# A change to a kernel

A Trainium2 kernel in raw Bass. Each change is traced through the code before it is run; then its result is given, and at the end why.

## The inputs

From the reference program:

~~~python
D_MODEL = 1024
BATCH = 1
SEQ = 512
DEPTH = 1
CHUNK = 64
N_META = 16
Q_BLOCK = 128
EPS = 1e-6
ROPE_THETA = 10000.0
CONV_W = 256
CONV_K = 3
MLA_HEADS = 8
QK_NOPE = 64
QK_ROPE = 32
QK_HEAD = QK_NOPE + QK_ROPE
V_HEAD = 64
MLA_W = MLA_HEADS * V_HEAD
Q_RANK = 256
KV_RANK = 128
RET_HEADS = 4
RET_HEAD = 64
RET_W = RET_HEADS * RET_HEAD
D_MIX = CONV_W + MLA_W + RET_W
IN_SPLITS = (CONV_W, CONV_W, CONV_W, CONV_W, Q_RANK, KV_RANK, QK_ROPE, MLA_W, RET_W, RET_W, RET_W, RET_W)
D_IN = int(np.sum(IN_SPLITS))
IN_OFFSETS = tuple(int(o) for o in np.cumsum(IN_SPLITS)[:-1])
MEM_LEN = 256
GLA_HEADS = 4
GLA_DK = D_MODEL // 8
GLA_DV = D_MODEL // 4
GLA_GATE_RANK = 16
GLA_GATE_TEMP = 16.0
GLA_CHUNK = 64
DSA_HEADS = 8
DSA_KV_HEADS = 2
DSA_HEAD_DIM = 128
IDX_HEADS = 8
IDX_DIM = 64
IDX_TOPK_MAX = 256
MEM_HEADS = 4
MEM_HEAD_DIM = D_MODEL // 4
N_GROUPS = 4
EXPERTS_PER_GROUP = 4
N_EXPERTS = N_GROUPS * EXPERTS_PER_GROUP
EXPERT_TOPK = 2
D_EXPERT = D_MODEL // 4
def setup_inputs(seed=0):
    out = dict(first_inputs(seed))
    for name, value in second_inputs(seed + 1).items():
        if name != "x":
            out[name + "_2"] = value
    return out
def setup_inputs(seed=0):
    import zlib
    import numpy as np
    out = dict(_drawn_inputs(seed))
    spreads = {}
    factors = {'conv_b': 3.946,
     'q_a_norm': 5.877,
     'kv_a_norm': 3.555,
     'q_norm': 8.0,
     'k_norm': 4.273,
     'g_mem_2': 6.32,
     'gla_norm_2': 31.957,
     'dsa_q_norm_2': 28.918,
     'dsa_k_norm_2': 26.239,
     'idx_k_norm_2': 14.692,
     'mem_q_norm_2': 8.0,
     'mem_k_norm_2': 7.805,
     'b_r1_2': 61.921,
     'b_r2_2': 56.877,
     'b_gla_a2_2': 3.387,
     'g_ffn_2': 8.0}
    for name, (base, spread) in spreads.items():
        noise = np.random.default_rng([zlib.crc32(name.encode()), seed]).standard_normal(out[name].shape)
        drawn = base * np.exp(spread * noise) if base else spread * noise
        out[name] = jnp.asarray(drawn.astype(out[name].dtype))
    for name, factor in factors.items():
        out[name] = (out[name] * factor).astype(out[name].dtype)
    return out
~~~

## The kernel

This version passes the check below. Parts that the changes do not touch are left out, as marked.

~~~python
from contextlib import ExitStack
import numpy as np
import concourse.bass as bass
from concourse import mybir
F32 = mybir.dt.float32
F32R = mybir.dt.float32r
ALU = mybir.AluOpType
ACTF = mybir.ActivationFunctionType
X = mybir.AxisListType.X
P = 128
D = 1024
KC = D // P
# ... lines 13 to 15 left out
L = SEQ + N_META
EPS = 1e-6
CHUNK = 64
QKN, QKR, VH = 64, 32, 64
QKH = QKN + QKR
MLA_H = 8
RET_H, RET_D = 4, 64
MEM = 256
GLA_H, GLA_DV = 4, 256
# ... lines 25 to 28 left out
N_EXP = 16
# ... lines 30 to 54 left out
    def done(self, *keys):
        self.count[self.section] += 1
        for key in keys:
            assert key not in self.at, key
            self.at[key] = (self.section, self.count[self.section])
        return self.sems[self.section], 1
    def after(self, *key):
        section, value = self.known.get(key, (self.section, 1)) if not self.ends else self.known[key]
        return self.sems[section], value
def weight_items(w):
    items = {}
    def add(name, src, cols, chunks=KC, per=2):
        n = sum(b - a for a, b in cols)
        units = []
        for k0 in range(0, chunks, per):
            pieces, at = [], 0
            for a, b in cols:
# ... lines 72 to 76 left out
    add("conv_a", w_in, [(C_CX, C_CC)])
# ... lines 78 to 82 left out
    add("mla_z", w_in, [(C_MZ, C_RQ)])
# ... lines 84 to 132 left out
BY_FEATURE = ("conv_a", "conv_b", "latent", "mla_z", "gla_q", "gla_k", "idx_q")
META_ROW = ("w_ukv0", "w_ukv1")
META_COLS = {"ret_qk": slice(256, 512), "ret_vz": slice(0, 256)}
META_BLOCKS = {"conv_a": 2, "conv_b": 2, "latent": 1}
def n_units(name):
    if name.startswith("w_ukv"):
        return 1
    return 1 if name.startswith("w_uq") else KC // 2
def banks_of(name):
    n = {"latent": 3, "mem_kv0": 2, "mem_kv1": 2, "mem_kv2": 2, "mem_kv3": 2}.get(name, NT)
    return list(range(n + (name in META_ROW))) + ["meta"] * (name in META_BLOCKS or name in META_COLS)
def item(*names):
    steps = []
    for name in names:
        if name in SMALL:
            steps += [("small", name)]
        else:
            steps += [("part", name, u, b) for u in range(n_units(name)) for b in banks_of(name)]
    return steps
def mla_order():
    pairs, turns = MLA_H // 2, MLA_H // 2 * NT
    fill = item("ret_qk", "ret_vz")
    fill = [fill[i:i + 2] for i in range(0, len(fill), 2)]
    fill[-1] += [("ret_start",)]
    fill += [[(p, h)] for h in range(RET_H) for p in ("ret_transposes", "ret_scores", "ret_values")]
    tail = item("w_out0")
    fill += [tail[0:2], tail[2:4]]
    def take():
        return fill.pop(0) if fill else []
    order = [("mla_transposes", 0), ("mla_transposes", 1)]
# ... lines 163 to 181 left out
    while fill:
# ... lines 183 to 185 left out
def spread(these, those):
    out, n = [], 0
    for i, step in enumerate(these):
        out += [step]
        while n < len(those) * (i + 1) // len(these):
            out += [those[n]]
            n += 1
    return out
def make_order():
    order = [("constants",), ("norm", "h")] + [("turn_h", k) for k in range(2)]
    for u in range(KC // 2 - 1):
        order += [("turn_h", 2 * u + 2), ("turn_h", 2 * u + 3)] + [("part", "latent", u, b) for b in range(3)]
    order += [("turn_h", "meta")] + [("part", "latent", KC // 2 - 1, b) for b in range(3)]
    order += [("part", "latent", u, "meta") for u in range(KC // 2)] + [("latent_sums",)] + item("k_rope")
    order += item("w_uq0", "w_uq1", "w_ukv0", "w_ukv1")
    order += [("mla_sums",)] + item("conv_a") + [("mla_norm", 0), ("mla_norm", 1)] + item("conv_b") + [("conv",)]
    order += [("mla_norm", t) for t in range(2, NT + 1)] + item("mla_z")
    last = item("w_out1")
    order += mla_order() + last[:4] + [("norm_scale", "mem")] + last[4:12] + [("norm", "mem")] + last[12:]
    fill = item("mem_kv0", "mem_kv1")
    order += fill[:4] + [("norm_scale", "h2")] + fill[4:] + [("norm", "h2")] + item("mem_kv2", "mem_kv3")
    order += [("section", "gla")] + item("small2", "gla_q", "gla_k")
# ... lines 208 to 214 stand in the diff
    scores = [("idx_scores", t, h) for t in range(1, NT) for h in range(IDX_H)]
    order += spread(scores, item("dsa_kv")) + [("dsa_scale", "k")]
# ... lines 217 to 224 stand in the diff
        steps += [[("dsa_values", j - 3)] * (j >= 3) + [("dsa_turn", j - 2)] * (2 <= j < n + 2) + [("dsa_scores", j)] * (j < n)]
    order += [x for s in spread(steps, [[p] for p in item("w_o00", "gate01", "w_o01")]) for x in s]
    gates, turns = item("gate10"), item("mem_q1")
    order += gates[:4] + [("mix_dsa",), ("mem_squares",), ("mem_scale", "k")] + gates[4:] + [("mem_prepare", "k")]
    order += item("mem_q0") + [("mem_scale", "q0")] + turns[:4] + [("mem_prepare", "q0")] + turns[4:] + [("mem_scale", "q1")]
    fill = item("w_o10", "gate11", "w_o11")
    order += fill[:2] + [("mem_prepare", "q1")]
    n = NT * MEM_H
    steps = []
    for j in range(n + 3):
        steps += [[("mem_values", j - 3)] * (j >= 3) + [("mem_turn", j - 2)] * (2 <= j < n + 2) + [("mem_scores", j)] * (j < n)]
    order += [x for s in spread(steps, [[p] for p in fill[2:]]) for x in s]
    fill = item("gate20")
    order += fill[:2] + [("mix_mem",)] + fill[2:] + item("w_o20", "gate21", "w_o21")
    order += [("mix", "merged"), ("section", "experts")]
    first = item("w_out20")
# ... lines 241 to 256 left out
def program(nc, w, out, known):
    order = make_order()
    items = weight_items(w)
    units, first_unit = [], {}
    for step in order:
        if step[0] == "small" or (step[0] == "part" and step[2] == step[3] == 0):
            first_unit[step[1]] = len(units)
# ... lines 264 to 270 left out
    with ExitStack() as ctx:
# ... lines 272 to 277 left out
        ps = ctx.enter_context(nc.psum_tensor("ps", [P, 8, 512], F32))
# ... lines 279 to 298 left out
        meta = sb("meta", [N_META, D], 97)
# ... lines 300 to 366 left out
        g_ki = sb("g_ki", [P, 2, SEQ], 94)
# ... lines 368 to 461 left out
        PE = Progress(nc, ctx, "tensor", sections, known)
        ACT = Progress(nc, ctx, "scalar", sections, known)
        DVE = Progress(nc, ctx, "vector", sections, known)
# ... lines 465 to 484 left out
        HEAD_STATS = {("dsa", "q0"): (0, 16), ("dsa", "q1"): (16, 32), ("dsa", "k"): (32, 40),
                      ("mem", "k"): (40, 48), ("mem", "q0"): (48, 56), ("mem", "q1"): (56, 64)}
# ... lines 487 to 506 left out
                    eng.dma_start(g_rows[row:row + n, :], src.rearrange("(c p) -> c p", p=P)).then_inc(gains_in[part], 16)
        def load_flags(eng, name):
            registers = [eng.alloc_register(f"{name}_active{i}") for i in range(16)]
            eng.wait_ge(*DVE.after("flags"))
            eng.load(registers, flags[0:1, 0:16])
            return registers
        def split_slot(g):
            if g < expert_unit:
                n = (g - (g > router_unit)) % SPLIT_SLOTS
                return w_hi[:, n, :], w_lo[:, n, :]
            i = (g - expert_unit) % E_SLOTS
            if i < 8:
                hi, lo = (w_hi, w_lo) if i < 4 else (more_hi, more_lo)
                return hi[:, i % 4, :], lo[:, i % 4, :]
            if i < 10:
                return far_hi[:, i - 8, :], far_lo[:, i - 8, :]
            both = gap_w if i == 10 else end_w
# ... lines 524 to 529 stand in the diff
        def slot_free(g):
            if g < expert_unit:
                before = g - (g > router_unit) - SPLIT_SLOTS
                return ("unit", before + (before >= router_unit)) if before >= 0 else None
            i = g - expert_unit
            if i >= E_SLOTS:
                return "unit", g - E_SLOTS
            return ("unit", expert_unit - 1) if i < 4 else ("routed", NT - 1) if i < 8 else ("resorted", KC - 1)
        y_hi = mix_hi[:, :, :].rearrange("p (t a) n -> p t (a n)", t=NT)
        y_lo = mix_lo[:, :, :].rearrange("p (t a) n -> p t (a n)", t=NT)
        def norm_dest(name):
            return (mem_hi, 0) if name == "mem" else (act_hi, N_META)
        def norm_lo(name):
            return mem_lo
        def MIX_NEEDS(tag, c, t):
            return DVE.after("go", c // 4, t, c // 2 % 2) if tag == "gla" else DVE.after("merged", 2, c // 4, t)
        def NORM_NEEDS(name, i):
            return [(DVE, ("x", "w_out1", i))] if name == "h2" else []
        def ITEM_NEEDS(name, u=0):
            if name == "latent":
                return [(DVE, ("lo", "h", 2 * u + 1))]
            if name in ("conv_a", "conv_b", "k_rope", "mla_z", "ret_qk", "ret_vz"):
                return [(DVE, ("lo", "h", KC - 1)), (DVE, ("meta_lo", "h"))]
            if name.startswith("w_uq"):
                return [(DVE, ("cq_lo", 1))]
            if name.startswith("w_ukv"):
                return [(DVE, ("ckv_lo", "meta"))]
            if name in ("w_out0", "w_out1"):
                return [(DVE, ("mix_lo", 2 * u + i) if u else ("conv_lo", i)) for i in range(2)]
            if name.startswith(("small2", "gla", "gate", "idx", "dsa", "mem_q")):
                return [(DVE, ("lo", "h2", KC - 1))]
            if name.startswith("mem_kv"):
                return [(DVE, ("lo", "mem", KC - 1))]
            if name.startswith("w_o0"):
                return [(DVE, ("mix_lo", "gla", KC - 1))]
            if name.startswith("w_o1"):
                return [(DVE, ("mix_lo", "dsa", KC - 1))]
            if name.startswith("w_out2"):
                return [(DVE, ("mix_lo", "merged", KC - 1))]
# ... lines 569 to 574 stand in the diff
                return [(ACT, ("cx", "meta"))] if b == "meta" else [(ACT, ("cx", b) if b < 2 else ("cb", b - 2))]
            if name == "conv_b":
                return [(DVE, ("cu", "meta"))] if b == "meta" else [(DVE, ("cu", b)) if b < 2 else (ACT, ("cz", b - 2))]
            if name == "latent":
                return [(DVE, ("ckv_lo", "meta"))] if b == "meta" else [(DVE, ("cq_lo", b) if b < 2 else ("ckv_lo",))]
            if name == "k_rope":
                return [(ACT, ("kr",))]
            if name.startswith("w_uq"):
                return [(ACT, ("q_raw", n, b))]
            if name.startswith("w_ukv"):
                return [(DVE, ("v_raw", n, b))]
            if name == "mla_z":
                return [(ACT, ("z_mla", b))]
            if name == "ret_qk":
                return [(DVE, ("rope_r", b, 3))]
            if name == "ret_vz":
# ... lines 591 to 613 left out
            if name.startswith("mem_kv"):
                return [(ACT, ("mkv", n, b))]
# ... lines 616 to 620 left out
        def _(sp):
# ... lines 622 to 625 left out
            for g, (chunks, n, pieces) in enumerate(units):
# ... lines 627 to 643 left out
                if g == first_unit["mem_kv1"] + 2:
# ... lines 645 to 647 left out
                if g == first_unit["w_out20"]:
# ... lines 649 to 664 left out
        def _(pool):
# ... lines 666 to 669 left out
            fill = [0]
            def split_low(upto):
                for g in range(fill[0], upto):
# ... lines 673 to 682 left out
                fill[0] = max(fill[0], upto)
# ... lines 684 to 693 left out
            for step, *a in order:
# ... lines 695 to 700 left out
                elif step == "small":
                    split_low(min(expert_unit, first_unit[a[0]] + 3))
                elif step == "part" and a[2] == 0:
                    split_low(min(expert_unit, first_unit[a[0]] + (4 if a[0] == "w_out21" else a[1] + 3)))
# ... lines 705 to 713 left out
        def _(pe):
            readers = {b: [] for b in range(8)}
            def claim(bank, *who):
                for engine, key in readers[bank]:
                    pe.wait_ge(*engine.after(*key))
                readers[bank] = list(who)
            def product(dst, l_hi, l_lo, r_hi, r_lo, start, stop, skip=False):
                pe.matmul(dst, l_hi, r_hi, start=start, stop=False, skip_group_check=skip)
                pe.matmul(dst, l_hi, r_lo, start=False, stop=False, skip_group_check=skip)
                return pe.matmul(dst, l_lo, r_hi, start=False, stop=stop, skip_group_check=skip)
            def small_item(name):
                (chunks, n, _), = items[name]
                g = first_unit[name]
# ... lines 727 to 730 left out
                wh, wl = [x[:, 0:KC * n].rearrange("p (k n) -> p k n", n=n) for x in split_slot(g)]
# ... lines 732 to 734 left out
                for k in range(KC):
                    mm = product(ps[0:n, 5, :], wh[:, k, :], wl[:, k, :], act_hi[:, k, N_META:L], act_lo[:, k, N_META:L],
                                 k == 0, k == KC - 1)
                if meta:
                    for k in range(KC):
                        mm = product(ps[0:n, 6, 0:N_META], wh[:, k, :], wl[:, k, :], act_hi[:, k, 0:N_META],
                                     act_lo[:, k, 0:N_META], k == 0, k == KC - 1)
                mm.then_inc(*PE.done(("unit", g), ("small", name)))
                pe.wait_ge(*ACT.after("small", name))
                claim(5, *item_readers(name, 0))
# ... lines 745 to 758 left out
            def part(name, u, b):
                g = first_unit[name] + u
                chunks, n, _ = items[name][u]
                last_u = n_units(name) - 1
                last_b = banks_of(name)[-1]
                a_hi, a_lo, off = operand(name)
                if b == 0:
                    if u == 0 or name in ("w_out0", "w_out1", "latent"):
                        for key in ITEM_NEEDS(name, u):
                            pe.wait_ge(*key[0].after(*key[1]))
                    pe.wait_ge(*low_by(g).after("w_lo", g))
                wh, wl = [x[:, 0:len(chunks) * n].rearrange("p (k n) -> p k n", n=n) for x in split_slot(g)]
                if name in META_COLS and b == "meta":
                    claim(4, (DVE, ("meta_add", name, u)))
                    cols = META_COLS[name]
                    for j, k in enumerate(chunks):
                        mm = product(ps[0:N_META, 4, 0:256], a_hi[:, k, 0:N_META], a_lo[:, k, 0:N_META], wh[:, j, cols],
# ... lines 776 to 783 stand in the diff
                        for j, k in enumerate(chunks):
                            at = P * (i + (2 if name == "latent" else 0))
                            cols = slice(at, at + P)
                            mm = product(ps[:, 4, N_META * i:N_META * (i + 1)], wh[:, j, cols], wl[:, j, cols],
                                         a_hi[:, k, 0:N_META], a_lo[:, k, 0:N_META],
                                         u == 0 and j == 0 and i == 0, u == last_u and j == len(chunks) - 1, skip=True)
                else:
                    for j, k in enumerate(chunks):
                        first = u == 0 and j == 0
# ... lines 793 to 803 stand in the diff
                    mm.then_inc(*PE.done(*keys))
            def norm(name, at=None):
                tiles = NORM_TILES[name]
                full = [t for t in tiles if t[2] == P]
                for k in range(KC) if at is None else [at] if at != "meta" else []:
                    bank = 4 + k % 4
                    claim(bank, (DVE, ("lo", name, k)))
                    for i, (_, scaled, _) in enumerate(full):
                        pe.wait_ge(*DVE.after("scaled", name, i))
                        tr = pe.transpose(ps[:, bank, P * i:P * i + P], scaled[:, P * k:P * k + P], ident[:, :])
                    tr.then_inc(*PE.done(("T", name, k)))
                if at == "meta":
                    claim(3, (DVE, ("meta_t", name)))
                    pe.wait_ge(*DVE.after("scaled", name, len(full)))
                    for k in range(KC):
                        tr = pe.transpose(ps[:, 3, N_META * k:N_META * (k + 1)], tiles[-1][1][:, P * k:P * k + P],
# ... lines 820 to 857 left out
            def mla_values(m):
# ... lines 859 to 864 left out
                dst = [ps[VH * i:VH * i + VH, 7, P * t:P * t + P] for i in range(2)]
                cols = [slice(VH * (2 * p + i), VH * (2 * p + i + 1)) for i in range(2)]
                for i in range(2):
                    pe.matmul(dst[i], v_sb[0:N_META, NT, cols[i]], probT_m[:, i, :], start=True, stop=False)
                for b in range(t + 1):
                    for i in range(2):
                        mm = pe.matmul(dst[i], v_sb[:, b, cols[i]], probT[:, i, P * b:P * b + P], start=False, stop=(b == t))
                mm.then_inc(*PE.done(("O", "mla", m)))
# ... lines 873 to 894 left out
            def ret_values(h):
# ... lines 896 to 900 left out
                for t in range(NT):
                    dst = ps[:, 0, RET_D * t:RET_D * (t + 1)]
                    pe.matmul(dst, sd_m[:, P * t:P * t + P], rv[0:N_META, NT, RET_D * h:RET_D * (h + 1)], start=True, stop=False)
                    for b in range(t + 1):
                        pe.wait_ge(*DVE.after("sd", h, b))
                        mm = pe.matmul(dst, sd[:, b, P * t:P * t + P], rv[:, b, RET_D * h:RET_D * (h + 1)],
                                       start=False, stop=(b == t))
                mm.then_inc(*PE.done(("rO", h)))
# ... lines 909 to 913 left out
                tr.then_inc(*PE.done(("low_t",)))
            def gla_decays(h):
                if h == 0:
                    pe.wait_ge(gla_in, 32)
                    pe.wait_ge(*ACT.after("low_t"))
                claim(7, (ACT, ("g_z", h)))
                pe.matmul(ps[:, 7, :], w_a2[:, P * h:P * h + P], low_t[:, :], start=True,
                          stop=True).then_inc(*PE.done(("g_z", h)))
            def gla_states(h):
                s = h % 2
                if h == 0:
                    for t in range(NT):
                        pe.wait_ge(*ACT.after("gv", 0, t))
                        pe.wait_ge(*ACT.after("gv", 1, t))
                claim(6, (ACT, ("g_keT", h)))
                pe.wait_ge(*DVE.after("g_ke", h))
                for t in range(NT):
                    tr = pe.transpose(ps[:, 6, P * t:P * t + P], g_ke[:, s, P * t:P * t + P], ident[:, :])
                tr.then_inc(*PE.done(("g_keT", h)))
                claim(7, (DVE, ("g_att", h)))
                for t in range(NT):
                    mm = pe.matmul(ps[:, 7, P * t:P * t + P], g_ki[:, s, P * t:P * t + P], g_qd[:, s, P * t:P * t + P],
                                   start=True, stop=True)
                mm.then_inc(*PE.done(("g_att", h)))
                pe.wait_ge(*ACT.after("g_keT", h))
                for pair in ((0, 2), (1, 3), (4, 6), (5,)):
                    bank = state_bank(pair[0])[0]
                    claim(bank, (DVE, ("g_state", h, pair[-1])))
                    for n in pair:
                        rows = slice(CHUNK * (n % 2), CHUNK * (n % 2) + CHUNK)
                        mm = pe.matmul(ps[:, bank, state_bank(n)[1]], g_keT[rows, s, P * (n // 2):P * (n // 2) + P],
                                       gv[rows, n // 2, GLA_DV * h:GLA_DV * (h + 1)], start=True, stop=True)
                    mm.then_inc(*PE.done(("g_upd", h, bank)))
            def gla_values(h):
                s = h % 2
                pe.wait_ge(*DVE.after("g_att", h))
                for t in range(NT):
                    bank = 4 + t % 2
# ... lines 952 to 958 left out
                    for half in range(2):
# ... lines 960 to 964 left out
                        mm = pe.matmul(ps[rows, bank, 0:GLA_DV], g_qd[:, s, CHUNK * n:CHUNK * (n + 1)], state[:, n, :],
                                       start=False, stop=True)
                    mm.then_inc(*PE.done(("g_o", h, t)))
# ... lines 968 to 999 left out
            def dsa_prepare(part):
# ... lines 1001 to 1021 left out
            def dsa_values(j):
# ... lines 1023 to 1027 left out
                for b in range(t + 1):
                    mm = pe.matmul(ps[:, 7, P * t:P * t + P], dv[:, b, P * g:P * g + P], d_probT[:, j % 2, P * b:P * b + P],
                                   start=(b == 0), stop=(b == t))
                mm.then_inc(*PE.done(("d_O", j)))
# ... lines 1032 to 1040 left out
            def mem_scores(j):
                h, t = divmod(j, NT)
                claim(4, (ACT, ("m_exp", j)))
                for c in range(2):
                    mm = pe.matmul(ps[:, 4, 0:MEM], mqT[:, 2 * h + c, P * t:P * t + P], mkT[:, 2 * h + c, :],
                                   start=(c == 0), stop=(c == 1))
                mm.then_inc(*PE.done(("m_S", j)))
# ... lines 1048 to 1053 left out
            def mem_values(j):
                h, t = divmod(j, NT)
                pe.wait_ge(*ACT.after("m_PT", j))
                for c in range(2):
# ... lines 1058 to 1060 left out
                    for b in range(2):
                        mm = pe.matmul(ps[:, bank, P * t:P * t + P], mv[:, b, 2 * P * h + P * c:2 * P * h + P * (c + 1)],
                                       m_probT[:, j % 2, P * b:P * b + P], start=(b == 0), stop=(b == 1))
                mm.then_inc(*PE.done(("m_O", j)))
# ... lines 1065 to 1073 left out
            def router(t):
# ... lines 1075 to 1078 left out
                for k in range(KC):
# ... lines 1080 to 1082 left out
                    mm = pe.matmul(ps[:, t, 0:20], act_lo[:, k, rows], router_w[:, k, 0:20], start=False, stop=(k == KC - 1),
                                   skip_group_check=True)
                mm.then_inc(*PE.done(("routed", t)))
# ... lines 1086 to 1093 left out
            def combine_sorted():
                pe.wait_ge(*DVE.after("combine"))
                claim(6, (DVE, ("combine_s",)))
                for s in range(NT):
                    for t in range(NT):
                        mm = pe.matmul(ps[:, 6, (N_EXP + 1) * s:(N_EXP + 1) * (s + 1)], perm[:, t, P * s:P * s + P].bitcast(F32),
                                       combine[:, t, :], start=(t == 0), stop=(t == NT - 1), skip_group_check=True)
                mm.then_inc(*PE.done(("combine_s",)))
            def resort():
# ... lines 1103 to 1105 left out
                for k in range(KC):
                    claim(k, (DVE, ("s_lo", k)))
                    for t in range(NT):
                        for i, x in enumerate((xs_hi, xs_lo)):
                            mm = pe.matmul(ps[:, k, :], x[:, t, P * k:P * k + P], perm[:, t, :], start=(t + i == 0),
                                           stop=(t == NT - 1 and i == 1))
                    mm.then_inc(*PE.done(("resorted", k)))
# ... lines 1113 to 1116 left out
            def down(v):
# ... lines 1118 to 1124 left out
                for n in range(2):
                    wh, wl = split_slot(g0 + n)
                    for c in range(2):
                        mm = product(ps[:, b0 + n, :], hid_hi[:, s, P * c:P * c + P], hid_lo[:, s, P * c:P * c + P],
                                     wh[:, 512 * c:512 * c + 512], wl[:, 512 * c:512 * c + 512], c == 0, c == 1)
                done = PE.done(("down", v), *([("unit", g0 + i) for i in range(2)] if s == NT - 1 else []))
                mm.then_inc(*done)
# ... lines 1132 to 1139 left out
            def visit(v):
# ... lines 1141 to 1143 left out
                with pe.If_ne(flag(v), 0):
                    claim(bank, (ACT, ("e_silu", v)), (DVE, ("hid", v)))
                    for k in range(KC):
# ... lines 1147 to 1150 left out
                        wh, wl = [x[:, 512 * (k % 2):512 * (k % 2) + 512] for x in split_slot(g0 + k // 2)]
                        rows = slice(P * s, P * s + P)
                        mm = product(ps[:, bank, :], mix_hi[:, k, rows], mix_lo[:, k, rows], wh, wl, k == 0, k == KC - 1)
                    done = PE.done(("up", v), *([("unit", g0 + i) for i in range(4)] if s == NT - 1 else []))
                    mm.then_inc(*done)
# ... lines 1156 to 1165 left out
            def unsort():
# ... lines 1167 to 1172 left out
                for t in range(NT):
                    for n in range(2):
                        bank = (2 + 2 * t + n) % 8
                        claim(bank, (DVE, ("x", LAST, t)))
                        for s in range(NT):
# ... lines 1178 to 1181 left out
                            mm = pe.matmul(ps[:, bank, :], p, y_lo[:, s, 512 * n:512 * n + 512], start=False, stop=(s == NT - 1))
                        mm.then_inc(*PE.done(("unsorted", t, n)))
# ... lines 1184 to 1205 left out
            for step, *a in order:
# ... lines 1207 to 1240 left out
                elif step == "gla_decays":
                    gla_decays(*a)
# ... lines 1243 to 1252 left out
                elif step == "dsa_prepare":
                    dsa_prepare(*a)
# ... lines 1255 to 1289 left out
        def _(act):
            fill = [0]
            def split_high(upto):
                for g in range(fill[0], upto):
                    if g == router_unit:
                        continue
                    chunks, n, _ = units[g]
                    a = len(chunks) * n
                    act.wait_ge(w_landed[raw_at(g)], landed[g])
                    if slot_free(g):
                        act.wait_ge(*PE.after(*slot_free(g)))
                    nc.scalar.activation(split_slot(g)[0][:, 0:a], raw_slot(g)[:, 0:a], ACTF.Copy).then_inc(*ACT.done(("w_hi", g)))
                fill[0] = max(fill[0], upto)
# ... lines 1303 to 1323 left out
            def norm(name):
# ... lines 1325 to 1329 left out
                if name == "h":
                    split_high(3)
# ... lines 1332 to 1353 left out
            def evict(name, b):
                n = int(name[-1]) if name[-1].isdigit() else 0
                rows = N_META if b == NT else P
                if name == "conv_a":
# ... lines 1358 to 1389 left out
                elif name.startswith("w_ukv"):
                    act.wait_ge(*PE.after("acc", name, b))
                    src = ps[0:rows, b, :].rearrange("p (h n) -> p h n", h=4)
                    dst = k_sb[0:rows, b, 384 * n:384 * n + 384].rearrange("p (h n) -> p h n", h=4)
                    nc.scalar.activation(dst[:, :, 0:QKN], src[:, :, 0:QKN], ACTF.Copy,
                                         scale=ss[0:rows, 2, NT + b:NT + b + 1]).then_inc(*ACT.done(("k_raw", n, b)))
                elif name == "mla_z":
# ... lines 1397 to 1404 left out
                elif name in ("gla_q", "gla_k"):
                    dst = gq if name == "gla_q" else gk
                    act.wait_ge(*PE.after("acc", name, b))
                    nc.scalar.activation(dst[:, b, :], ps[:, b, :], ACTF.Copy).then_inc(*ACT.done((name, b)))
# ... lines 1409 to 1423 left out
                elif name.startswith(("dsa_q", "mem_q")):
# ... lines 1425 to 1431 left out
                    else:
                        act.wait_ge(*DVE.after(tag + "k_ss", 2 + i))
                    sq2 = d_sq if tag == "d" else m_sq
                    nc.scalar.activation(sq2[:, i % 2, :], ps[:, b, :], ACTF.Square).then_inc(*ACT.done((tag + "q_sq", i)))
                    dst = dq[:, b, 512 * n:512 * n + 512] if tag == "d" else mq[:, b, :]
                    nc.scalar.activation(dst, ps[:, b, :], ACTF.Copy).then_inc(*ACT.done(("dq" if tag == "d" else "mq", n, b)))
                elif name == "dsa_kv":
                    act.wait_ge(*PE.after("acc", name, b))
                    if b >= 2:
                        act.wait_ge(*DVE.after("dk_ss", b - 2))
                    nc.scalar.activation(d_sq[:, b % 2, 0:256], ps[:, b, 0:256], ACTF.Square).then_inc(*ACT.done(("dk_sq", b)))
                    nc.scalar.activation(dk[:, b, :], ps[:, b, 0:256], ACTF.Copy).then_inc(*ACT.done(("dk", b)))
                    nc.scalar.activation(dv[:, b, :], ps[:, b, 256:512], ACTF.Copy).then_inc(*ACT.done(("dv", b)))
                elif name.startswith("mem_kv"):
                    act.wait_ge(*PE.after("acc", name, b))
                    if (n, b) == (0, 0):
# ... lines 1448 to 1454 stand in the diff
                    nc.scalar.activation(mix_hi[:, k, :], ps[:, k, :], ACTF.Copy,
                                         scale=col("g_ffn_2", k)).then_inc(*ACT.done(("s_hi", k)))
            def visit(v):
                act.wait_ge(*PE.after("up", v))
                if v:
                    act.wait_ge(*ACT.after("e_silu", v - 1))
                    act.wait_ge(*DVE.after("hid", v - 1))
                else:
                    act.wait_ge(*DVE.after("combine_s"))
                nc.scalar.activation(e_silu[:, :], ps[:, v % NT, 0:D_EXP], ACTF.Silu,
                                     scale=combine_s[:, v % NT, N_EXP:N_EXP + 1]).then_inc(*ACT.done(("e_silu", v)))
            def unsort():
                for s in range(NT):
                    act.wait_ge(*PE.after("permT", s))
                    nc.scalar.activation(permT[:, s, :], ps[:, s % 2, :], ACTF.Copy).then_inc(*ACT.done(("permT", s)))
                for s in range(NT):
# ... lines 1471 to 1475 left out
            def gla_decays(h):
# ... lines 1477 to 1495 left out
                nc.scalar.activation(g_ki[:, s, :], gab[:, :], ACTF.Exp, scale=-k).then_inc(*ACT.done(("g_e2", h)))
# ... lines 1497 to 1534 left out
            def head_transposed(tag, c, dst, n, gain):
                act.wait_ge(*PE.after(tag, c))
                nc.scalar.activation(dst, ps[:, 4 + c % 4, 0:n], ACTF.Copy, scale=gain).then_inc(*ACT.done((tag, c)))
            def dsa_scale(part):
                a, b = HEAD_STATS["dsa", part]
                rsqrt_start(("dsa", part), (ss[:, 3, a:b], ss[:, 4, a:b]))
            def dsa_prepare(part):
# ... lines 1542 to 1635 left out
                if section == "gla":
                    act.dma_start(w_a2[:, :], w["w_gla_a2_2"][0]).then_inc(gla_in, 16)
                    act.dma_start(scan_mask[:, :], w["c_scan"]).then_inc(gla_in, 16)
                elif section == "experts":
                    act.dma_start(r_bias[:, 0:4], w["b_r1_2"][0].partition_broadcast(P)).then_inc(route_in, 16)
                    act.dma_start(r_bias[:, 4:20], w["b_r2_2"][0].partition_broadcast(P)).then_inc(route_in, 16)
                    act.dma_start(iota[:, :], w["c_iota"].partition_broadcast(P)).then_inc(sort_in, 16)
                    act.dma_start(before_t[:, :], w["c_before"]).then_inc(sort_in, 16)
            def mla_sums():
                act.wait_ge(*PE.after("T", "h", KC - 1))
                act.wait_ge(*PE.after("T", "h", "meta"))
                act.dma_start(mla_mask[:, :], w["c_mla_mask"]).then_inc(mask_in, 16)
                for i, (kind, t) in enumerate(HEAD_TILES):
                    rows = P if t < NT else N_META
                    x = q_sb if kind == "q" else k_sb
                    act.wait_ge(*(ACT.after("q_raw", 1, t) if kind == "q" else DVE.after("kr_in", t)))
# ... lines 1652 to 1657 stand in the diff
                if h >= 2:
                    act.wait_ge(*PE.after(*last_scores(tag, h - 2)))
                nc.scalar.activation(dst[0:width, h % 2, :], ps[0:width, bank, :], ACTF.Copy).then_inc(*ACT.done(("qT", tag, h)))
            def mla_scores(j):
                n = P * (turn_of(j)[1] + 1)
                act.wait_ge(*DVE.after("nmax", "mla", j))
                x = prob[:, j % 3, 0:N_META + n]
                nc.scalar.activation(x, x, ACTF.Exp, bias=sm[:, 1, j:j + 1], scale=mla_scale(j),
                                     accum_out=sm[:, 2, j:j + 1]).then_inc(*ACT.done(("exp", "mla", j)))
            def mla_turn(j):
                n = P * (turn_of(j)[1] + 1)
                act.wait_ge(*PE.after("PT", "mla", j))
                if j >= 2:
                    act.wait_ge(*PE.after("O", "mla", j // 2 - 1))
                nc.scalar.activation(probT[:, j % 2, 0:n], ps[:, 6, 0:n], ACTF.Copy).then_inc(*ACT.done(("PT", "mla", j)))
            def ret_start():
# ... lines 1674 to 1702 left out
            steps = {"mla_sums": mla_sums, "mla_scores": mla_scores, "mla_turn": mla_turn, "ret_start": ret_start,
                     "ret_values": ret_values, "ret_norm": ret_norm, "mix_mla": mix_mla, "mix_ret": mix_ret, "gla_low": gla_low, "gla_decays": gla_decays,
                     "gla_states": gla_states, "gla_values": gla_values, "mix": mix, "idx_key": idx_key, "idx_norm": idx_norm,
                     "idx_scores": idx_scores, "dsa_prepare": dsa_prepare, "dsa_scale": dsa_scale, "dsa_scores": dsa_scores,
# ... lines 1707 to 1711 left out
            for step, *a in order:
                if step == "part" and a[0].startswith("gate") and a[1] == a[2] == 0:
                    b, n = int(a[0][4]), int(a[0][5])
                    if b:
                        act.wait_ge(*DVE.after("gate_sum", b - 1, n, NT - 1))
                    else:
                        act.wait_ge(*PE.after("rel", NT - 1, IDX_H - 1))
                    c = D * b + 512 * n
                    act.dma_start(gate_bias[:, n, :], w["b_gate_2"][0, c:c + 512].partition_broadcast(P)).then_inc(bias_in[n], 16)
                if step == "small":
                    split_high(min(expert_unit, first_unit[a[0]] + 3))
                    small(*a)
                elif step == "part":
                    if a[2] == 0:
                        split_high(min(expert_unit, first_unit[a[0]] + (4 if a[0] == "w_out21" else a[1] + 3)))
                    if a[1] == n_units(a[0]) - 1:
                        evict(a[0], a[2])
                elif step == "norm":
                    norm(*a)
# ... lines 1731 to 1736 stand in the diff
                elif step == "latent_sums":
                    rsqrt_start(("lat",), (ss[:, 1, 0:9], ss[:, 2, 0:9]))
                elif step == "weights":
                    split_high(min(len(units), expert_unit + a[0]))
                elif step == "router_weights":
                    act.wait_ge(*DVE.after("r_scaled"))
                    nc.scalar.activation(router_w[:, :, 0:20], raw_slot(router_unit)[:, 0:20 * KC].rearrange("p (k n) -> p k n", n=20),
                                         ACTF.Copy).then_inc(*ACT.done(("w_hi", router_unit)))
                elif step == "ffn_tile":
                    ffn_tile(*a)
                elif step == "resort":
                    resort()
                elif step == "mla_transposes":
                    q_transposed("mla", a[0], QKH, qT, 6)
                elif step == "ret_transposes":
                    q_transposed("ret", a[0], RET_D, rqT, 0)
                elif step == "gla_rstd":
# ... lines 1754 to 1761 left out
        def _(dve):
# ... lines 1763 to 1823 left out
            def evict(name, b):
# ... lines 1825 to 1844 left out
                elif name.startswith("w_ukv"):
                    dve.wait_ge(*ACT.after("k_raw", n, b))
                    src = ps[0:rows, b, :].rearrange("p (h n) -> p h n", h=4)
                    dst = v_sb[0:rows, b, 256 * n:256 * n + 256].rearrange("p (h n) -> p h n", h=4)
                    dve.tensor_scalar(dst, src[:, :, QKN:P], ss[0:rows, 2, NT + b:NT + b + 1], None,
# ... lines 1850 to 1906 left out
            def meta_add(name, u):
                dst = rqk[0:N_META, NT, 256:512] if name == "ret_qk" else rv[0:N_META, NT, :]
                src = ps[0:N_META, 4, 0:256]
                dve.wait_ge(*PE.after("meta_acc", name, u))
                if u == 0:
                    dve.tensor_copy(dst, src).then_inc(*DVE.done(("meta_add", name, u)))
                else:
                    dve.wait_ge(*DVE.after("meta_add", name, u - 1))
                    dve.tensor_tensor(dst, src, dst, ALU.add).then_inc(*DVE.done(("meta_add", name, u)))
                if name == "ret_qk" and u == KC // 2 - 1:
                    dve.wait_ge(*DVE.after("meta_add", name, u))
                    x3 = dst.rearrange("p (h n) -> p h n", h=RET_H)
# ... lines 1919 to 1955 left out
            def gla_decays(h):
# ... lines 1957 to 1978 left out
                dve.tensor_tensor(g_ki[:, s, :], gk[:, h, :], g_ki[:, s, :], ALU.mult).then_inc(*DVE.done(("g_ki", h)))
            def gla_states(h):
# ... lines 1981 to 1984 left out
                for n in range(7):
                    bank, cols = state_bank(n)
# ... lines 1987 to 1989 left out
                    upd = ps[:, bank, cols]
# ... lines 1991 to 1997 left out
            def gla_rstd(n):
# ... lines 1999 to 2052 left out
            def dsa_scale(part):
# ... lines 2054 to 2074 left out
            def softmax_step(tag, j, count, largest, probs, scale):
# ... lines 2076 to 2080 left out
                if j < count:
                    dve.wait_ge(*DVE.after(tag + "_max", j))
                    if j == 0:
                        dve.wait_ge(*DVE.after(tag + "q_scale", "q1"))
# ... lines 2085 to 2248 left out
            def mem_low(upto):
                for g in range(mem_fill[0], upto):
                    if low_by(g) is DVE:
                        hi, lo = split_slot(g)
                        dve.wait_ge(*ACT.after("w_hi", g))
                        dve.tensor_tensor(lo, raw_slot(g), hi.bitcast(F32),
                                          ALU.subtract).then_inc(*DVE.done(("w_lo", g)))
                mem_fill[0] = max(mem_fill[0], upto)
            def split_low(upto):
                for g in range(fill[0], upto):
# ... lines 2259 to 2263 left out
                fill[0] = max(fill[0], upto)
# ... lines 2265 to 2276 left out
            def conv():
# ... lines 2278 to 2341 left out
            def k_transposed(tag, h, width, dst, bank):
# ... lines 2343 to 2345 left out
                dve.tensor_copy(dst[0:width, h % 2, :],
# ... lines 2347 to 2401 left out
                    dve.tensor_tensor(y_ret[:, t, :], y_ret[:, t, :], z_ret[:, t, :], ALU.mult).then_inc(*DVE.done(("y_ret", t)))
            def mix_mla():
                for c in range(4):
                    dve.wait_ge(*ACT.after("mix_hi", 2 + c))
                    low_part(("mix_lo", 2 + c), mix_lo[:, 2 + c, :], z_mla[:, c, :], mix_hi[:, 2 + c, :])
            def mix_ret():
                for c in range(4, 6):
                    dve.wait_ge(*ACT.after("mix_hi", 2 + c))
                    low_part(("mix_lo", 2 + c), mix_lo[:, 2 + c, :], ps[:, 6 + c % 2, :], mix_hi[:, 2 + c, :], col("ret_norm"))
            steps = {"router_weights": router_weights, "ffn_tile": ffn_tile, "router": router, "top_round": top_round, "norm": norm, "norm_scale": norm_scale, "conv": conv, "latent_sums": latent_sums, "mla_sums": mla_sums,
                     "mla_norm": mla_norm, "mla_scores": mla_scores, "mla_turn": mla_turn, "mla_values": mla_values,
                     "ret_scores": ret_scores, "mla_prob": mla_prob, "ret_norm": ret_norm, "mix_mla": mix_mla, "mix_ret": mix_ret, "gla_decays": gla_decays,
                     "gla_states": gla_states, "gla_rstd": gla_rstd, "mix": mix, "idx_norm": idx_norm,
                     "idx_scores": idx_scores, "dsa_scale": dsa_scale, "dsa_scores": dsa_scores,
                     "mix_dsa": mix_dsa, "mem_scale": mem_scale, "mem_scores": mem_scores,
                     "mix_mem": mix_mem, "mem_squares": mem_squares, "route": route, "sort": sort, "visit": visit, "finish": finish,
# ... lines 2418 to 2425 stand in the diff
                    dve.tensor_copy(gains[:, :], ps[:, 7, 0:64]).then_inc(*DVE.done(("gains",)))
                    dve.wait_ge(*DVE.after("gains"))
# ... lines 2428 to 2433 stand in the diff
                        evict(a[0], a[2])
                elif step == "weights":
                    split_low(min(len(units), expert_unit + a[0]))
                elif step == "resort":
                    resort()
                elif step == "combine_s":
                    combine_sorted()
                    active = load_flags(dve, "dve")
                elif step == "mla_transposes":
                    k_transposed("mla", a[0], QKH, kT, 4)
                elif step == "ret_transposes":
                    k_transposed("ret", a[0], RET_D, rkT, 1)
                elif step == "dsa_turn":
                    if a[0] == NT * DSA_H - 1:
                        dsa_scores(a[0] + 1)
                elif step == "mem_turn":
# ... lines 2450 to 2458 left out
def constants():
# ... lines 2460 to 2479 left out
    mm = np.arange(N_META)[:, None]
    decay_m = np.stack([np.exp(g * (c + N_META - mm)) for g in log_g]) * RET_D ** -0.5
# ... lines 2482 to 2511 left out
~~~

## The check

Each version is built for the chip and then run in the instruction-level simulator with its race detector on. The run must end, and the outputs must be finite and agree with the reference within bounds. A version can fail by a data race, a semaphore race, a deadlock, NaN or inf, wrong values, a read of memory that it has not written, or a refusal by the build. The simulator fills memory that was never written with NaN and refuses most reads of bytes that still belong to an earlier tile.

## Change 1, to the kernel above

~~~diff
--- before.py
+++ after.py
@@ -208,7 +208,7 @@
     order += [("gla_low",), ("gla_decays", 0)] + item("gla_v0") + [("gla_decays", 1)] + item("gla_v1")
     fill = item("gla_g0")
     order += [x for h in (0, 1) for x in (("gla_states", h), ("gla_values", h))]
-    order += fill[:4] + [("gla_decays", 2)] + fill[4:8] + [("gla_rstd", 0)] + fill[8:12] + [("gla_decays", 3)] + fill[12:]
+    order += [("gla_decays", 2)] + fill[:8] + [("gla_decays", 3), ("gla_rstd", 0)] + fill[8:]
     order += [x for h in (2, 3) for x in (("gla_states", h), ("gla_values", h))]
     fill = item("gla_g1")
     order += fill[:4] + [("gla_rstd", 1)] + fill[4:8] + [("idx_norm",)] + fill[8:] + [("idx_key",)] + item("idx_q") + [("mix", "gla"), ("section", "dsa")]
@@ -217,8 +217,8 @@
     rounds = [("top_round", t, i) for t in range(1, NT) for i in range(TOPK // 8)]
     dense = item("dsa_q0") + [("dsa_prepare", "k"), ("dsa_scale", "q0")] + item("dsa_q1")
     gates = item("gate00")
-    dense += [("dsa_prepare", "q0"), ("dsa_scale", "q1")] + gates[:12]
-    order += spread(dense, rounds) + [("dsa_prepare", "q1")] + gates[12:]
+    dense += [("dsa_prepare", "q0")] + gates[:4]
+    order += spread(dense, rounds) + [("dsa_scale", "q1")] + gates[4:12] + [("dsa_prepare", "q1")] + gates[12:]
     n = NT * DSA_H
     steps = []
     for j in range(n + 3):
@@ -524,6 +524,8 @@
             return both[:, 0, :], both[:, 1, :]
         mem_end = first_unit["mem_kv3"] + n_units("mem_kv3")
         def low_by(g):
+            if first_unit["mla_z"] <= g < first_unit["mla_z"] + n_units("mla_z"):
+                return DVE
             if first_unit["mem_kv0"] <= g < mem_end:
                 return DVE if (g - first_unit["mem_kv0"]) % 2 else POOL
             return DVE if g == router_unit or g >= expert_unit and (g - expert_unit) % E_UNITS >= 4 else POOL
@@ -569,6 +571,8 @@
             if name.startswith("w_o2"):
                 return [(DVE, ("mix_lo", "mem", KC - 1))]
             raise KeyError(name)
+        def bank_at(name, b):
+            return b + 2 if name in ("mem_kv1", "mem_kv3") else b
         def item_readers(name, b):
             n = int(name[-1]) if name[-1].isdigit() else 0
             if name == "conv_a":
@@ -776,8 +780,9 @@
                                      wl[:, j, cols], j == 0, j == len(chunks) - 1)
                     mm.then_inc(*PE.done(("unit", g), ("meta_acc", name, u)))
                     return
+                at_bank = 4 if b == "meta" else bank_at(name, b)
                 if u == 0:
-                    claim(4 if b == "meta" else b, *item_readers(name, b))
+                    claim(at_bank, *item_readers(name, b))
                 if b == "meta":
                     pe.wait_ge(*DVE.after("meta_lo", "h"))
                     for i in range(META_BLOCKS[name]):
@@ -793,11 +798,11 @@
                         last = u == last_u and j == len(chunks) - 1
                         if name in BY_FEATURE:
                             cols = slice(P * b, P * b + P)
-                            mm = product(ps[:, b, :], wh[:, j, cols], wl[:, j, cols],
+                            mm = product(ps[:, at_bank, :], wh[:, j, cols], wl[:, j, cols],
                                          a_hi[:, k, off:off + SEQ], a_lo[:, k, off:off + SEQ], first, last)
                         else:
                             rows = slice(off + P * b, off + P * b + P) if b < NT else slice(0, P)
-                            mm = product(ps[:, b, 0:n], a_hi[:, k, rows], a_lo[:, k, rows], wh[:, j, :], wl[:, j, :],
+                            mm = product(ps[:, at_bank, 0:n], a_hi[:, k, rows], a_lo[:, k, rows], wh[:, j, :], wl[:, j, :],
                                          first, last)
                 keys = [("unit", g)] * (b == last_b) + [("acc", name, b)] * (u == last_u)
                 if keys:
@@ -1448,7 +1453,7 @@
                         act.wait_ge(x_away, 16 * NT)
                         act.wait_ge(*DVE.after("scaled", "h2", NT - 1))
                     dst = (mk if n < 2 else mv)[:, b, 512 * (n % 2):512 * (n % 2) + 512]
-                    nc.scalar.activation(dst, ps[:, b, :], ACTF.Copy).then_inc(*ACT.done(("mkv", n, b)))
+                    nc.scalar.activation(dst, ps[:, bank_at(name, b), :], ACTF.Copy).then_inc(*ACT.done(("mkv", n, b)))
             def resort():
                 for k in range(KC):
                     act.wait_ge(*PE.after("resorted", k))
@@ -1652,6 +1657,8 @@
                     if i >= 2:
                         act.wait_ge(*DVE.after("hss", *HEAD_TILES[i - 2]))
                     nc.scalar.activation(sq[0:rows, i % 2, :], x[0:rows, t, :], ACTF.Square).then_inc(*ACT.done(("hsq", kind, t)))
+                    if i == 5:
+                        split_high(first_unit["conv_a"] + 3)
                 rsqrt_start(("head",), (ss[:, 3, 0:72], ss[:, 4, 0:72]))
             def q_transposed(tag, h, width, dst, bank):
                 act.wait_ge(*PE.after("qT", tag, h))
@@ -1731,6 +1738,7 @@
                 elif step == "norm_scale":
                     norm_scale(*a)
                 elif step == "conv":
+                    split_high(first_unit["mla_z"] + 3)
                     for b in range(2):
                         act.wait_ge(*DVE.after("cy", b))
                         nc.scalar.activation(mix_hi[:, b, :], cy[:, b, :], ACTF.Copy).then_inc(*ACT.done(("conv_hi", b)))
@@ -2418,8 +2426,10 @@
                      "unsort": unsort}
             active = []
             fill = [expert_unit]
-            mem_fill = [first_unit["mem_kv0"]]
+            mem_fill = [first_unit["mla_z"]]
             for step, *a in order:
+                if step == "conv":
+                    mem_low(first_unit["mla_z"] + 2)
                 if step == "constants":
                     dve.memset(ss[:, 0:3, 0:NT + 1], 1.0).then_inc(*DVE.done(("ss0", "h")))
                     dve.wait_ge(*PE.after("gains"))
@@ -2428,6 +2438,8 @@
                 elif step == "part":
                     if a[0].startswith("mem_kv") and a[2] == 0:
                         mem_low(min(mem_end, first_unit[a[0]] + a[1] + 3))
+                    if a[0] == "mla_z" and a[2] == 0:
+                        mem_low(first_unit[a[0]] + min(n_units(a[0]), a[1] + 3))
                     if a[0] in META_COLS and a[2] == "meta":
                         meta_add(*a[0:2])
                     elif a[1] == n_units(a[0]) - 1:
~~~

### Trace

1. The diff, hunk by hunk.
 - `gla_decays 2/3` and `gla_rstd 0` move around `gla_g0` (PE bank 7, slot buffers `g_ki`, `g_qd`, `g_ke`, scratch `gab`).
 - `dsa_scale q1` and `gates[4:12]` leave the spread list and follow the top rounds.
 - `low_by` gives the four `mla_z` units to DVE.
 - `bank_at` sends `mem_kv1` and `mem_kv3` to banks 2 and 3. `part` claims and writes `at_bank`, and ACT's evict reads `bank_at`.
 - ACT gains `split_high(conv_a + 3)` at `i == 5` of `mla_sums`, and `split_high(mla_z + 3)` at `conv`.
 - DVE's `mem_fill` starts at `mla_z`. `mem_low` runs at `conv` (to mla_z+2) and at each `mla_z` u with bank 0.

2. `mla_order` comes after the new gla region's predecessors and is unchanged, so the gla order comes first. Before: 4 parts, decays 2, 4 parts, rstd 0, 4 parts, decays 3, 4 parts. After: decays 2, 8 parts, decays 3, rstd 0, 8 parts. `item("gla_g0")` is 4 units x 4 banks = 16 steps, so every part appears once. Its evicts are at u=3, which is `fill[12:]`, after rstd 0 in both orders.
 PE bank 7: `gla_states(1)` leaves reader `("g_att", 1)`; decays 2 claims bank 7, waits for it, and leaves `g_z 2`; decays 3 waits for that. `gla_states(2)` claims bank 7 for `g_att` and waits for `g_z 3`. Bank 7 is ordered throughout.

3. Can the slot buffers be overwritten early? Decays 2 writes slot 0, last read by `gla_values(0)`; decays 3 writes slot 1, last read by `gla_values(1)`. Both of these precede the decays in PE order before and after the change. The ACT and DVE waits in the heads of `gla_decays` are left out. PE's decays 2 itself only waits for `g_att 1`, so the protection cannot be an accident of the four parts: ACT and DVE have no wait in non-evicting parts u=0 that would cover `g_o`. No printed line shows a fault. ACT, DVE and PE all walk the same `order`, so decays and rstd form no cycle.

4. DSA order. `gates` has 16 entries, cut as [:4], [4:12], [12:], all used once. `spread(dense, rounds)` reaches `len(rounds)` at its last i, so every round is emitted. `dsa_scale q1` still follows all of `dsa_q1` and precedes `dsa_prepare q1`. Its statistics are columns 16 to 32 of `ss`, apart from q0's 0 to 16. The first softmax step waits on `("dq_scale", "q1")`, which is still earlier in DVE order. The gate bias DMA triggers at gates[0], which is still in the dense list, and its wait on `rel` names scores finished earlier. PE's four gate units stay in increasing order, so `split_high` and `split_low` stay monotone. The question closes on counts.

5. `low_by` for `mla_z`. PE waits `low_by(g).after("w_lo", g)`, which now names DVE. The writer is `mem_low`, with `if low_by(g) is DVE`. Range by hand: at `conv`, g = mla_z+0, +1; at u=0, min(4,3)=3 adds +2; at u=1, 4 adds +3; u=2 and 3 add nothing. At `mem_kv0` u=0 the loop runs from mla_z+4, over the `ret` and `w_out` units (POOL, skipped), to mem_kv0+2. All four keys are made once, each before PE needs it. Pool's skip and SP's raw-slot wait are in left-out lines; both already have to serve alternate owners for `mem_kv`.

6. Does `mem_low` read unwritten bytes? It takes the whole slot: `dve.tensor_tensor(lo, raw_slot(g), hi.bitcast(F32)`. ACT writes only `0:a`. For `mla_z`, C_MZ to C_RQ is MLA_W = 512 columns and `per=2`, so a = 1024. The expert code slices slots to `512 * c + 512` with c up to 1, and `mem_kv` units are also 2 x 512 through the same line. The width is fully written. All operands are SBUF, legal on DVE. The old `lo` contents are guarded: ACT's `w_hi` waited for PE's unit on that slot, and DVE waits for `w_hi`.

7. Can the new placement deadlock? At `conv_b` u=3 ACT already does `split_high(conv_b+6)`, i.e. through mla_z+1. Its raw slot waits for the low part of an older unit. With two or more raw slots that is at latest conv_b+3, a Pool unit, not the now delayed mla_z+0. At `conv` ACT needs w_hi of mla_z+2. Even with two raw slots this needs DVE's w_lo of mla_z+0, which DVE issues before `conv()`, needing only w_hi of mla_z+0, already issued. Four split slots would release mla_z+2 by PE unit conv_b+2, and PE finishes conv_b without any later ACT step: its bank claims are conv_a's `cx` and `cb`. ACT does the split before waiting for `cy`; DVE's `mem_low` asks only for +0 and +1, so there is no cycle.
 At u=1 DVE waits for w_hi of mla_z+3; ACT issues it at its own u=1, `split_high(mla_z+4)`. It closes.

8. ACT at `mla_sums` i=5. At `w_ukv1` it had split to conv_a+1, so only conv_a+2 is new. With four slots it waits for unit conv_a-2 = `w_ukv0`; with three, `w_ukv1`. PE's `w_ukv` parts wait on `q_raw` and on DVE's `v_raw`, both issued before `mla_sums`. The raw slot needs at most conv_a+1's low part, which Pool's u+3 rule reaches at `w_ukv1`. HEAD_TILES has 4 q and 5 k tiles, so i=5 exists, and a later `split_high` finds `fill` advanced and skips it.

9. Banks of `mem_kv`. kv0 claims banks 0 and 1. kv1 claims 2 and 3: their readers are `w_out1`'s DVE results, evicted earlier, or whoever claimed later, since `claim` waits by physical bank. kv2 claims 0 and 1 and waits for `mkv 0,b`; kv3 claims 2 and 3 and waits for `mkv 1,b`. `gla_q` claims 0 to 3 and waits for `mkv 2,*` and `mkv 3,*`. The Trainium skill's PSUM page has two engines on one bank and quadrant colliding; each reuse here waits for the bank's reader. `norm` h2 uses banks 4 to 7 (`4 + k % 4`), disjoint. A group starts with `start` on its own bank and never shares it.

10. Do the reader and the writer agree on the bank? Writer `ps[:, at_bank, 0:n]`; reader `ps[:, bank_at(name, b), :]`, n=512. `item_readers` lists only ACT for `mem_kv`, so no DVE reader remains on the old bank. For other names `at_bank` is b, `w_ukv` b=4 included; for meta the matmul still names bank 4, as the claim does. `bank_at` stands beside `low_by`, outside the engine functions, so it is in scope. The `mkv (0,0)` wait on `x_away` stays first in ACT order, covering `mkv 1`.

11. Weighing: no fault follows from a printed line. The riskiest new access is the full-width DVE low split of `mla_z`, closed by `dve.wait_ge(*ACT.after("w_hi", g))` with a = 1024; next is kv1's bank 2, closed by `claim(at_bank, ...)`. The remaining doubt is the unseen waits of `gla_decays` and the raw-slot refill. The version is expected to pass.

Verdict before the run: it passes the check (chance of passing: 85 in 100).

### Result

The version failed with a data race.

~~~text
RaceCondition: Single-core race (core 0)
READ(g_qd_130) without proper synchronization with prior op WRITE(g_qd_130) which is DVE instruction #505, but this READ is only synchronized with DVE instructions through #504.
Prior Instruction I-15080 : DVE TensorScalarPtr wait:S[scalar_done_gla]>=76 out=[dt.float32@g_qd_130_set:[[1024, 128], [1, 512]]] in=[dt.float32@gq_116_set+1024:[[2048, 128], [1, 512]], 0.08838834764831845, dt.float32@g_qd_130_set:[[1024, 128], [1, 512]]] op0=AluOpType.mult reverse0=False op1=AluOpType.mult reverse1=False apply_transpose=False is_tensor_scalar_addr=False is_scalar_tensor_tensor=True is_tensor_tensor_scan=False negate_second_output=False  update:S[vector_done_gla]++1
Current Instruction I-4389 :  PE Matmult wait:S[scalar_done_gla]>=81 out=[dt.float32@ps_set+3584:[[4096, 128], [1, 128]]] in=[dt.float32@g_qd_130_set:[[1024, 128], [1, 128]], dt.float32@g_ki_131_set:[[1024, 128], [1, 128]]] start_tensor_calc=True stop_tensor_calc=True tile_size=(128, 128) tile_position=(0, 0) 
~~~

## Trying a fix

PE instruction I-4389 writes `ps` at 3584, which is 7 times 512, so bank 7, and reads the first slot of `g_qd`. The write it misses, DVE #505, reads `gq` at 1024, twice 512, so h is 2. Before the `g_att` matmuls PE waits for `g_ke`, for the older bank readers and, through `claim(7, ...)`, for ACT's `g_z` 3. None names `g_qd` or `g_ki`. With `gla_rstd` 0 ahead of `gla_decays` 3, ACT's `g_z` 3 likely carried a later DVE count along; the moved `order` line ended that. PE therefore needs its own wait for both operands. DVE's `("g_ki", h)` is signalled by the last printed write of DVE's `gla_decays`, likely after `g_qd`, so one wait serves every head and keeps the new order. No other printed place shows the same slip.

~~~diff
--- before.py
+++ after.py
@@ -937,4 +937,5 @@
                 tr.then_inc(*PE.done(("g_keT", h)))
                 claim(7, (DVE, ("g_att", h)))
+                pe.wait_ge(*DVE.after("g_ki", h))
                 for t in range(NT):
                     mm = pe.matmul(ps[:, 7, P * t:P * t + P], g_ki[:, s, P * t:P * t + P], g_qd[:, s, P * t:P * t + P],
~~~

The wait stands before the first read of `g_qd` and `g_ki`, and the DVE count of `g_ki` should include #505. DVE makes that key in `gla_decays`, which every head runs before its `gla_states`, so no cycle is expected. No memory or semaphore is added. The main risk is a second unseen dependence in the moved DSA steps, such as `dsa_scale` q1, which run after this point. Chance of passing: 80 in 100.

The patched version passed the check.

The run confirms that PE's wait for `("g_ki", h)` closes the race and that no second fault stood behind it; the patched version was not run on a chip. It cures the fault and gives up no part of the change. The wait holds only the `g_att` matmuls and what PE issues after them. Beside `DVE.after("g_ke", h)` the wait would also hold back the transposes. The ACT chain through `gla_rstd` and the place of `g_qd` before `g_ki` were guesses at left-out lines. The passing run bears out the second, since the wait for `g_ki` reaches #505; the first stays a guess.

## Why change 1 failed

The rule: a read of what another engine writes needs a wait that reaches that write, directly or through a chain. These lines had none of their own before the change either; what stood between decays 2 and head 2's states likely supplied it.

A chip is exposed too: the Trainium skill's architecture page says engines synchronise only through semaphores. The `gla_g0` parts may hide the race in time, but guarantee nothing (not run).

The trace in hindsight. Step 3 went wrong. It asked only whether the slots can "be overwritten early", the write-after-read side, and concluded that "the protection cannot be an accident". No step asked who had written `g_qd` and `g_ki` before the attention matmuls read them. Step 2 examined the same instructions for bank 7 alone and called it ordered. Step 11 repeated the miss: it said that "no fault follows from a printed line" and ranked the `mla_z` split and the `mem_kv1` bank as the riskiest accesses.

The printed code tells the heads apart. Head 1 is covered by PE's wait for `g_att` of head 0, and head 3 by that of head 2, since DVE makes those keys after the later head's decays. Head 0 is covered likely through `gv` of item 1. Head 2 has only what stands between decays 2 and its states, which is exactly what hunk one of the change reorders. The patched version gives every head the wait directly.

Step 2 also opens with a false statement, that "the gla order comes first": `make_order` puts `mla_order` before the gla region. The failure does not turn on it.

To carry over. When a change reorders steps, list for each read of what another engine writes the writer and the wait that reaches it; where a read has no wait of its own, find the chain through another engine and check that the moved step was not a link in it.
